# A change to a kernel

A Trainium2 kernel in raw Bass for eight cores. Each change is traced through the code before it is run; then its result is given, and at the end why.

## The inputs

From the reference program:

~~~python
D_MODEL = 1024
BATCH = 8
SEQ = 2048
DEPTH = 4
DEC_BATCH = 128
DEC_SEQ = 1
N_MIXERS = 2
N_POOL_LAYERS = (DEPTH + 1) // 2
N_GMLP_LAYERS = DEPTH // 2
POOL_WINDOWS = (2, 4, 8, 16)
POOL_GROUP = D_MODEL // len(POOL_WINDOWS)
POOL_BUF = max(POOL_WINDOWS) - 1
CHUNK = 128
GMLP_GROUPS = 8
GMLP_WIDTH = D_MODEL
GMLP_GC = GMLP_WIDTH // GMLP_GROUPS
D_FF = ((8 * D_MODEL // 3 + 255) // 256) * 256
EPS = 1e-6
def setup_inputs(seed: int = 0) -> dict:
    key = jax.random.key(seed)
    ks = jax.random.split(key, 24)
    D, F = D_MODEL, D_FF
    nrm = lambda k, shape, s: jax.random.normal(k, shape, jnp.float32) * s
    return {
        "x_prompt": nrm(ks[0], (BATCH, SEQ, D), 1.0),
        "x_sample": nrm(ks[1], (DEC_BATCH, DEC_SEQ, D), 1.0),
        "state_pool": nrm(ks[2], (N_POOL_LAYERS, DEC_BATCH, POOL_BUF, D), 1.0),
        "c_prompt": nrm(ks[3], (BATCH, D), 1.0),
        "c_sample": nrm(ks[4], (DEC_BATCH, D), 1.0),
        "w_ada": nrm(ks[5], (DEPTH, D, 6 * D), 0.5 * D ** -0.5),
        "b_ada": nrm(ks[6], (DEPTH, 6 * D), 0.02),
        "norm_mix": 1.0 + nrm(ks[7], (DEPTH, D), 0.05),
        "norm_ffn": 1.0 + nrm(ks[8], (DEPTH, D), 0.05),
        "norm_final": 1.0 + nrm(ks[9], (D,), 0.05),
        "pool_w_grp": nrm(ks[10], (N_POOL_LAYERS, len(POOL_WINDOWS), POOL_GROUP, POOL_GROUP), POOL_GROUP ** -0.5),
        "pool_scale": 1.0 + nrm(ks[11], (N_POOL_LAYERS, D), 0.1),
        "pool_w_out": nrm(ks[12], (N_POOL_LAYERS, D, D), D ** -0.5),
        "gmlp_w_in": nrm(ks[13], (N_GMLP_LAYERS, D, 2 * GMLP_WIDTH), D ** -0.5),
        "gmlp_ln_g": 1.0 + nrm(ks[14], (N_GMLP_LAYERS, GMLP_WIDTH), 0.05),
        "gmlp_ln_b": nrm(ks[15], (N_GMLP_LAYERS, GMLP_WIDTH), 0.02),
        "gmlp_w_s": nrm(ks[16], (N_GMLP_LAYERS, GMLP_GROUPS, CHUNK, CHUNK), CHUNK ** -0.5),
        "gmlp_b_s": 1.0 + nrm(ks[17], (N_GMLP_LAYERS, GMLP_GROUPS, CHUNK), 0.05),
        "gmlp_w_out": nrm(ks[18], (N_GMLP_LAYERS, GMLP_WIDTH, D), GMLP_WIDTH ** -0.5),
        "ffn_w_gate": nrm(ks[19], (DEPTH, D, F), D ** -0.5),
        "ffn_w_up": nrm(ks[20], (DEPTH, D, F), D ** -0.5),
        "ffn_w_down": nrm(ks[21], (DEPTH, F, D), F ** -0.5),
    }
~~~

## The kernel

This version passes the check below. Parts that the changes do not touch are left out, as marked.

~~~python
import dataclasses
from contextlib import ExitStack
from typing import Callable
import numpy as np
import concourse.bass as bass
import concourse.mybir as mybir
from concourse.bass_utils import run_bass_kernel_spmd
F32 = mybir.dt.float32
BF16 = mybir.dt.bfloat16
AF = mybir.ActivationFunctionType
ALU = mybir.AluOpType
D = 1024
FF = 2816
# ... lines 14 to 20 left out
class Signal:
# ... lines 22 to 24 left out
        self.after = {}
        self.known = False
    def up(self, *event, by=1):
        self.value += by
        self.after[event] = self.value
        return self.handle, by
    def at(self, *event):
        return self.handle, self.after[event] if self.known else 0
    def last(self):
        return self.handle, max(self.after.values(), default=0)
class Waits:
    def __init__(self, engine):
        self.engine = engine
        self.seen = {}
    def wait_ge(self, handle, value):
        if self.seen.get(handle.name, 0) < value:
            self.engine.wait_ge(handle, value)
            self.seen[handle.name] = value
# ... lines 43 to 47 left out
class Ring:
    def __init__(self, n):
        self.n = n
        self.next = 0
        self.place = {}
        self.owner = [None] * n
        self.freed = {}
        self.earlier = {}
        self.kept = set()
    def take(self, owner, freed, n=1, keep=False):
        if owner in self.place:
            return self.place[owner]
# ... lines 60 to 63 left out
        self.place[owner] = p
        before = []
        for q in range(n):
# ... lines 67 to 70 left out
            if keep:
                self.kept.add(p + q)
        self.earlier[owner] = before
        return p
    def drop(self, owner):
        self.kept.discard(self.place[owner])
# ... lines 77 to 79 left out
class Stages:
# ... lines 81 to 102 left out
    down: Callable = skip
# ... lines 104 to 108 left out
class Cfg:
    def __init__(self, SEQ=2048, DEPTH=4):
# ... lines 111 to 117 left out
        self.order = [self.SB] + list(range(self.SB))
# ... lines 119 to 124 left out
def cv_layout(DEPTH):
    NPOOL = (DEPTH + 1) // 2
    NG = max(DEPTH // 2, 1)
    segs = [("b_ada", DEPTH * 48), ("norm_mix", DEPTH * 8), ("norm_ffn", DEPTH * 8),
# ... lines 129 to 135 left out
def walk(p, cfg, plan):
    order, SB = cfg.order, cfg.SB
    ada = {"layer": 0, "next": 0}
    def load(tile):
        plan.get(tile)
# ... lines 141 to 143 left out
    def ada_pop(n=1):
        for _ in range(n):
            i, t = ada["layer"], ada["next"]
            if i >= cfg.DEPTH:
                return
            load(("ada", i, t))
            p.ada_tile(i, t)
            free(("ada", i, t))
# ... lines 152 to 155 left out
            ada["layer"], ada["next"] = (i + 1, 0) if t == 23 else (i, t + 1)
    def ada_need(i, m):
        while ada["layer"] < cfg.DEPTH and (ada["layer"], ada["next"]) <= (i, 4 * m + 3):
            ada_pop()
    def ada_ahead(i, n):
        if ada["layer"] <= i:
            ada_pop(n)
    def pipeline(stages, i):
        for step in range(len(order) + len(stages) - 1):
            if i is not None:
                ada_ahead(i, 2)
            for k, stage in enumerate(stages):
                if 0 <= step - k < len(order):
                    stage(order[step - k])
# ... lines 170 to 184 left out
    def outproj(i):
        def stage(b):
            if b == order[0]:
# ... lines 188 to 191 left out
            if b == order[-1]:
# ... lines 193 to 195 left out
    def pool(i):
        late = []
        def stage(b):
            if b == order[0]:
# ... lines 200 to 216 left out
            if b == order[-1]:
# ... lines 218 to 245 left out
    def down(i, gi):
        grp = cfg.ffn_groups[gi]
        def stage(b):
            if b == order[0]:
                ada_need(i, 5)
                for t in grp:
                    load(("down", i, t))
            p.down(i, gi, b)
            if b == order[-1]:
                for t in grp:
                    free(("down", i, t))
        return stage
    def ffn(i):
        for gi, grp in enumerate(cfg.ffn_groups):
# ... lines 260 to 266 left out
            if gi < len(cfg.ffn_groups) - 1:
                for b in order:
                    down(i, gi)(b)
                ada_ahead(i + 1, 1)
        return down(i, len(cfg.ffn_groups) - 1)
    def final(b):
        for tt in cfg.tiles(b) if cfg.blocks[b].n_p else ["s"]:
# ... lines 274 to 278 left out
    before = xload
# ... lines 280 to 296 left out
        before = ffn(i)
    pipeline([before, norm_a("fin"), final], None)
class Plan:
    def __init__(self, cfg, sg):
        self.cfg, self.sg = cfg, sg
# ... lines 302 to 306 left out
        self.before = {}
# ... lines 308 to 310 left out
    def get(self, tile):
        if tile not in self.slot:
            s = self.unused.pop(0)
            self.slot[tile] = s
            self.previous[tile] = self.holder.get(s)
            self.holder[s] = tile
    def put(self, tile):
        if tile not in self.ended:
            self.ended.add(tile)
            self.unused.append(self.slot[tile])
    def use(self, region, owner, signal, *event):
        if (region, owner) not in self.before:
            self.before[(region, owner)] = self.freed.get(region)
# ... lines 324 to 327 left out
    def xload(self, tt):
        if tt not in self.stage:
            self.stage[tt] = len(self.stage) % 2
        last = ("xin", tt, 0 if tt == "s" else 1)
        for region in (("R0a", "R0b"), ("R1",))[self.stage[tt]]:
            self.use(region, ("x", tt), self.sg.acc, *last)
# ... lines 334 to 339 left out
    def z(self, i, tt):
        last = ("mix", i, min(tt + 1, self.cfg.NTT - 1), 1)
        self.use(("R2a", "R2b", "R3")[tt % 3], ("z", i, tt), self.sg.acc, *last)
# ... lines 343 to 366 left out
        if tt not in self.out:
# ... lines 368 to 370 left out
class Signals:
    def __init__(self, nc, stack):
        def new(name):
            return Signal(stack.enter_context(nc.semaphore(name)))
        self.acc = new("acc")
# ... lines 376 to 379 left out
        self.slot_in = [new("slot_in%d" % s) for s in range(NSLOT)]
# ... lines 381 to 390 left out
        self.cond_new = new("cond_new")
# ... lines 392 to 394 left out
        self.h_new = new("h_new")
# ... lines 396 to 399 left out
        self.ones_new = new("ones_new")
        self.colv_new = new("colv_new")
        self.mod_new = new("mod_new")
        self.amod_new = new("amod_new")
        self.xv_new = new("xv_new")
# ... lines 405 to 421 left out
            s.value = 0
            s.known = True
    def every(self):
        return ([self.acc, self.sq_read, self.y_read, self.consts_in, self.pmat_in, self.scale_in, self.ws_in,
                 self.cb_in, self.out_hist, self.out_np, self.out_ns, self.out_v, self.cond_new, self.xa_new,
                 self.sq_new, self.rstd_new, self.h_new, self.za_new, self.ln_new, self.v_new, self.ya_new,
                 self.ones_new, self.colv_new, self.mod_new, self.amod_new, self.xv_new, self.x_new, self.gated,
                 self.t_new, self.hs_new, self.grp_scaled, self.zv_new, self.pl_new, self.row_new, self.ws_new,
                 self.stat_new, self.vn_new, self.wk_new, self.prod, self.y_new, self.yv_new]
                + self.slot_in + self.x_in + self.hist_in + self.out_y)
def last_read(cfg, tile):
# ... lines 433 to 439 stand in the diff
        "u": ("u", i, 2 * t + 1, end),
        "gate": ("gate", i, t, 1, end),
        "up": ("up", i, t, 1, end),
        "down": ("down", i, t // 4, end, 7),
    }[kind]
def build_program(cfg):
    SEQ, DEPTH, NTT, TOK = cfg.SEQ, cfg.DEPTH, cfg.NTT, cfg.TOK
    blocks, order, SB = cfg.blocks, cfg.order, cfg.SB
    NPOOL = (DEPTH + 1) // 2
    NG = max(DEPTH // 2, 1)
    nc = bass.Bass("TRN2", target_bir_lowering=False)
    def din(name, shape):
        return nc.dram_tensor(name, list(shape), F32, kind="ExternalInput").ap()
    def dout(name, shape):
        return nc.dram_tensor(name, list(shape), F32, kind="ExternalOutput").ap()
# ... lines 455 to 460 left out
    w_ada = din("w_ada", [DEPTH, D, 6 * D])
    b_ada = din("b_ada", [DEPTH, 6 * D])
    norm_mix = din("norm_mix", [DEPTH, D])
    norm_ffn = din("norm_ffn", [DEPTH, D])
# ... lines 465 to 476 left out
    ffn_w_down = din("ffn_w_down", [DEPTH, FF, D])
# ... lines 478 to 482 left out
    segs, cvoff, NCV = cv_layout(DEPTH)
    NCVT = (NCV + 127) // 128
    st = ExitStack()
    def sb(name, shape, dt):
        return st.enter_context(nc.sbuf_tensor(name, list(shape), dt))
    xT = sb("xT", [128, 8, TOK], F32)
    hT = sb("hT", [128, 8, TOK], BF16)
    wk = sb("wk", [128, 8, TOK], BF16)
    wsl = sb("wsl", [128, NSLOT, 2048], BF16)
    mod = sb("mod", [128, 2, 48, 17], F32)
    Amod = sb("Amod", [128, 2, 2, 8, 17], F32)
    colv = sb("colv", [128, NCVT * 128], F32)
    cstt = sb("cstt", [128, NCST], F32)
    ones_m = sb("ones_m", [128, 128], BF16)
    ones_1 = sb("ones_1", [128, 128], BF16)
    scT = sb("scT", [128, 8, 17], BF16)
    rstd = sb("rstd", [128, 2, 512], F32)
    tmp = sb("tmp", [128, 3, 512], F32)
    sq = sb("sq", [128, 3, 512], BF16)
    hs32 = sb("hs32", [128, 8, 16], F32)
    hlast = sb("hlast", [128, 8, 16], F32)
    t16 = sb("t16", [128, 8, 16], F32)
    t16b = sb("t16b", [128, 2, 16], F32)
    small = sb("small", [128, 64], F32)
    ws00 = sb("ws00", [128, 8], F32)
    bs0 = sb("bs0", [128, 8], F32)
    vnT = sb("vnT", [128, 8, 16], F32)
# ... lines 510 to 515 stand in the diff
    R1 = arena[:, 1056:2080]
    R2 = arena[:, 2112:3136]
    R3 = arena[:, 3168:3680]
    stage = [R0, R1]
    zt = [R2[:, 0:512].bitcast(BF16), R2[:, 512:1024].bitcast(BF16), R3.bitcast(BF16)]
    vt = [R2[:, 0:512].bitcast(BF16), R2[:, 512:1024].bitcast(BF16), arena[:, 0:512].bitcast(BF16)]
    wss = R0.rearrange("p (g s) -> p g s", g=8)
    WsT = R3.bitcast(BF16).rearrange("p (g t) -> p g t", g=8)
    hist = [wk[:, 6 + t, 0:2048].bitcast(F32) for t in range(2)]
    ident = cstt[:, 0:128]
    maskT = cstt[:, 128:256]
    sel = cstt[:, 320:352]
    E0 = cstt[:, 352:480]
    sg = Signals(nc, st)
    plan = Plan(cfg, sg)
    banks = Ring(8)
    sq_ring = Ring(3)
    tmp_ring = Ring(3)
    rstd_ring = Ring(2)
# ... lines 535 to 540 stand in the diff
        return wsl[:, plan.slot[tile], :].rearrange("p (j n) -> p j n", j=2)
    def wgroups(tile):
        return wsl[:, plan.slot[tile], :].rearrange("p (g k n) -> p g k n", g=4, k=2)
    def span(b):
        return slice(blocks[b].c0, blocks[b].c0 + blocks[b].n)
    def x_written(kind, c, b):
        if kind != "in":
            return [sg.x_new.at(kind, c, b)]
        past = []
        if blocks[b].n_p:
            past.append((sg.xa_new if c < 4 else sg.xv_new).at(cfg.tiles(b)[-1]))
        if blocks[b].sample:
# ... lines 553 to 557 left out
        i, wh = key
# ... lines 559 to 567 left out
    def tensor_program(pe):
        w = Waits(pe)
        def bank(owner, *freed, keep=False):
            p = banks.take(owner, freed, len(freed), keep)
            for signal, event in banks.earlier[owner]:
                w.wait_ge(*signal.at(*event))
            return p
        def weights(tile):
            w.wait_ge(*sg.slot_in[plan.slot[tile]].at(tile))
        def start():
            w.wait_ge(*sg.consts_in.last())
            for t in range(NCVT):
                n = min(128, NCV - t * 128)
                p = bank(("cv", t), (sg.colv_new, (t,)))
                pe.transpose(ps[:, p, 0:n], R3[0:n, t * 128:(t + 1) * 128], ident[0:n, 0:n]).then_inc(
                    *sg.acc.up("cv", t))
            p = bank(("cc",), (sg.cond_new, (0,)))
            for c in range(8):
# ... lines 586 to 601 stand in the diff
            if tt == "s":
                p = bank(("xin", tt, 0), (sg.xv_new, (tt,)))
                w.wait_ge(*sg.x_in[q].at(tt))
                for c in range(8):
                    ins = pe.transpose(ps[:, p, c * 16:(c + 1) * 16], stage[q][0:NS, c * 128:(c + 1) * 128],
                                       ident[0:NS, 0:NS])
                ins.then_inc(*sg.acc.up("xin", tt, 0))
                return
            p = bank(("xin", tt), (sg.xa_new, (tt,)), (sg.xv_new, (tt,)))
            w.wait_ge(*sg.x_in[q].at(tt))
            for half in range(2):
                for c in range(4):
                    ins = pe.transpose(ps[:, p + half, c * 128:(c + 1) * 128],
                                       stage[q][:, (4 * half + c) * 128:(4 * half + c + 1) * 128], ident)
                ins.then_inc(*sg.acc.up("xin", tt, half))
        def norm_a(key, b):
            n = blocks[b].n
            p = bank(("norm", key, b), (sg.rstd_new, (key, b, 0)), keep=True)
            w.wait_ge(*sg.ones_new.last())
            for c in range(8):
                q = sq_ring.place.get(("norm", key, b, c), 0)
                w.wait_ge(*sg.sq_new.at("norm", key, b, c))
                ins = pe.matmul(ps[:, p, 0:n], ones_m[:, :], sq[:, q, 0:n], start=c == 0, stop=c == 7)
# ... lines 625 to 627 left out
        def norm_b(i, wh, b):
            banks.drop(("norm", (i, wh), b))
        def row_out(owner, src, ready):
            p = bank(owner, (sg.row_new, owner), (sg.row_new, owner))
            w.wait_ge(*ready)
            for c in range(8):
                ins = pe.transpose(ps[0:16, p + c // 4, (c % 4) * 128:(c % 4 + 1) * 128], src[:, c, :], ident)
            ins.then_inc(*sg.acc.up(*owner))
        def pool_sample(i):
            tile = ("grp", i, 0)
            p = bank(("hist", i), (sg.pl_new, (i, 7)))
# ... lines 639 to 646 left out
            p = bank(("mix", i, "s"), (sg.wk_new, ("mix", i, "s")))
            weights(tile)
            w.wait_ge(*sg.grp_scaled.at(i, 1))
            w.wait_ge(*sg.pl_new.at(i, 7))
            for g in range(4):
                for oc in range(2):
                    ch = 2 * g + oc
                    for k in range(2):
                        ins = pe.matmul(ps[:, p, ch * 16:(ch + 1) * 16],
# ... lines 656 to 658 left out
        def pool_z(i, tt):
            tile = ("grp", i, 0)
            p = bank(("z", i, tt), (sg.za_new, (i, tt)), (sg.zv_new, (i, tt)))
            weights(tile)
            w.wait_ge(*sg.grp_scaled.at(i, 1))
            for g in range(4):
                w.wait_ge(*sg.h_new.at(i, 0, 2 * g + 1, h_tile(tt)))
# ... lines 666 to 671 left out
        def pool_mix(i, tt):
            z, zp = zt[tt % 3], zt[(tt - 1) % 3]
            w.wait_ge(*sg.pmat_in.last())
            for quad in range(2):
                p = bank(("mix", i, tt, quad), (sg.wk_new, ("mix", i, tt, quad)))
                w.wait_ge(*(sg.zv_new if quad else sg.za_new).at(i, tt))
                for ci in range(4):
                    c = 4 * quad + ci
                    wi = c // 2
                    kind = 0 if tt else 8
                    ins = pe.matmul(ps[:, p, ci * 128:(ci + 1) * 128], z[:, c * 128:(c + 1) * 128],
                                    pmat[:, (kind + wi) * 128:(kind + wi + 1) * 128], start=True, stop=tt == 0)
# ... lines 684 to 687 left out
        def pool_last(i):
            row_out(("np", i), hlast, sg.h_new.at("last", i, 7))
        def gmlp_prep(i):
            p = bank(("ws0", i), (sg.ws_new, (i, "w")))
            w.wait_ge(*sg.ws_in.at(i))
            pe.matmul(ps[:, p, 0:8], E0, R0[:, 0:1024:128], start=True, stop=True).then_inc(*sg.acc.up("ws0", i))
            for half in range(2):
                p = bank(("wst", i, half), (sg.ws_new, (i, "t", 4 * half + 3)))
# ... lines 696 to 698 left out
            for half in range(2):
                p = bank(("cb", i, half), (sg.ws_new, (i, "c", 4 * half + 3)))
# ... lines 701 to 705 left out
        def v_acc(i, tt, c0, npart):
            p = bank(("v", i, tt), (sg.v_new, (i, tt)), (sg.v_new, (i, tt)))
            for t in range(4):
                weights(("v", i, t))
                for k in range(8):
                    w.wait_ge(*sg.h_new.at(i, 0, k, h_tile(tt)))
                    ins = pe.matmul(ps[0:npart, p + t // 2, (t % 2) * 256:(t % 2 + 1) * 256],
                                    hT[:, k, c0:c0 + npart], wcols(("v", i, t))[:, k, :], start=k == 0, stop=k == 7)
# ... lines 714 to 717 left out
        def v_mix(i, tt):
            p = bank(("vmix", i, tt), (sg.wk_new, ("vmix", i, tt, 3)), (sg.wk_new, ("vmix", i, tt, 7)))
# ... lines 720 to 726 left out
        def v_sample(i):
            v_acc(i, "s", SEQ, NS)
            p = bank(("vz", i), (sg.vn_new, (i, 7)))
# ... lines 730 to 734 left out
        def u_tile(i, t):
            for oc2 in range(2):
                oc = 2 * t + oc2
                for b in order:
                    n = blocks[b].n
                    p = bank(("u", i, oc, b), (sg.prod, ("u", i, oc, b)))
                    weights(("u", i, t))
                    for k in range(8):
                        w.wait_ge(*sg.h_new.at(i, 0, k, b))
                        ins = pe.matmul(ps[:, p, 0:n], wcols(("u", i, t))[:, k, oc2 * 128:(oc2 + 1) * 128],
                                        hT[:, k, span(b)], start=k == 0, stop=k == 7)
                    ins.then_inc(*sg.acc.up("u", i, oc, b))
        def outproj(i, b):
            n = blocks[b].n
            for oc in range(8):
                tile = ("out", i, oc // 2)
                p = bank(("out", i, b, oc), (sg.x_new, (("mix", i), oc, b)))
                weights(tile)
                for k in range(8):
                    w.wait_ge(*mix_written(i, k, b))
                    ins = pe.matmul(ps[:, p, 0:n], wcols(tile)[:, k, (oc % 2) * 128:(oc % 2 + 1) * 128],
                                    wk[:, k, span(b)], start=k == 0, stop=k == 7)
                ins.then_inc(*sg.acc.up("out", i, b, oc))
        def gate_up(i, gi, t):
            for fc in range(2):
                for b in order:
                    n = blocks[b].n
                    pg = bank(("gate", i, t, fc, b), (sg.sq_new, ("silu", i, t, fc, b)))
                    weights(("gate", i, t))
                    for k in range(8):
                        w.wait_ge(*sg.h_new.at(i, 1, k, b))
                        ins = pe.matmul(ps[:, pg, 0:n], wcols(("gate", i, t))[:, k, fc * 128:(fc + 1) * 128],
                                        hT[:, k, span(b)], start=k == 0, stop=k == 7)
                    ins.then_inc(*sg.acc.up("gate", i, t, fc, b))
                    pu = bank(("up", i, t, fc, b), (sg.prod, ("ffn", i, t, fc, b)))
                    weights(("up", i, t))
                    for k in range(8):
                        ins = pe.matmul(ps[:, pu, 0:n], wcols(("up", i, t))[:, k, fc * 128:(fc + 1) * 128],
                                        hT[:, k, span(b)], start=k == 0, stop=k == 7)
                    ins.then_inc(*sg.acc.up("up", i, t, fc, b))
        def down(i, gi, b):
            grp = cfg.ffn_groups[gi]
            n, nk = blocks[b].n, 2 * len(grp)
            for oc in range(8):
                p = bank(("down", i, gi, b, oc), (sg.x_new, (("ffn", i, gi), oc, b)))
                for kk in range(nk):
                    tile = ("down", i, grp[kk // 2])
                    weights(tile)
                    w.wait_ge(*sg.prod.at("ffn", i, grp[kk // 2], kk % 2, b))
                    ins = pe.matmul(ps[:, p, 0:n], wrows(tile)[:, kk % 2, oc * 128:(oc + 1) * 128],
                                    wk[:, kk, span(b)], start=kk == 0, stop=kk == nk - 1)
                ins.then_inc(*sg.acc.up("down", i, gi, b, oc))
        def final(b):
            banks.drop(("norm", "fin", b))
            for tt in cfg.parts(b):
                npart = NS if tt == "s" else 128
                here = (sg.ya_new if plan.by_act(tt) else sg.yv_new, (tt,))
                p = bank(("y", tt), here, here)
                for c in range(8):
                    q = tmp_ring.place.get(("y", tt, c), 0)
# ... lines 795 to 800 left out
        walk(Stages(start=start, ada_tile=ada_tile, xload=xload, norm_a=norm_a, norm_b=norm_b,
                    pool_sample=pool_sample, pool_z=pool_z, pool_mix=pool_mix, pool_last=pool_last,
                    gmlp_prep=gmlp_prep, v_rows=v_rows, v_mix=v_mix, v_sample=v_sample, u_tile=u_tile,
                    outproj=outproj, gate_up=gate_up, down=down, final=final), cfg, plan)
    def scalar_program(act):
        w = Waits(act)
        def start():
            w.wait_ge(*sg.acc.at("cc"))
            p = banks.place.get(("cc",), 0)
            act.activation(out=scT[:, :, :], in_=ps[:, p, 0:136].rearrange("p (c n) -> p c n", c=8),
                           func=AF.Silu).then_inc(*sg.cond_new.up(0))
        def xload(tt):
            if tt == "s":
                return
            p = banks.place.get(("xin", tt), 0)
            w.wait_ge(*sg.acc.at("xin", tt, 0))
# ... lines 817 to 832 left out
        def norm_rstd(key, b, reader):
            n = blocks[b].n
            p = banks.place.get(("norm", key, b), 0)
# ... lines 836 to 839 left out
            w.wait_ge(*sg.ones_new.last())
            act.activation(out=rstd[:, r, 0:n], in_=ps[:, p, 0:n], func=AF.Ln, bias=epsc[:, :],
                           scale=1.0).then_inc(*sg.rstd_new.up(key, b, 0))
            w.wait_ge(*sg.rstd_new.at(key, b, 0))
            act.activation(out=rstd[:, r, 0:n], in_=rstd[:, r, 0:n], func=AF.Exp,
                           scale=-0.5).then_inc(*sg.rstd_new.up(key, b, 1))
        def norm_b(i, wh, b):
            blk = blocks[b]
            last = (sg.hs_new, (i, wh, 7)) if blk.sample else (sg.t_new, (i, wh, 7, b))
            norm_rstd((i, wh), b, last)
            for c in range(8):
                sh = mod[:, i % 2, 24 * wh + c, 0:1]
# ... lines 852 to 858 stand in the diff
                        if c == 0 and i >= 2:
                            w.wait_ge(*sg.acc.at("np", i - 2))
                        act.activation(out=hlast[:, c, :], in_=tmp[:, q, blk.n_p - 16:blk.n_p], func=AF.Identity,
                                       bias=sh, scale=1.0).then_inc(*sg.h_new.up("last", i, c))
                if blk.sample:
                    w.wait_ge(*sg.hs_new.at(i, wh, c))
                    act.copy(out=hT[:, c, SEQ:SEQ + NS], in_=hs32[:, c, :]).then_inc(*sg.h_new.up(i, wh, c, b))
        def pool_z(i, tt):
            p = banks.place.get(("z", i, tt), 0)
            for past in plan.earlier(("R2a", "R2b", "R3")[tt % 3], ("z", i, tt)):
                w.wait_ge(*past)
            w.wait_ge(*sg.acc.at("z", i, tt, 0))
            act.copy(out=zt[tt % 3][:, 0:512], in_=ps[:, p, :]).then_inc(*sg.za_new.up(i, tt))
        def ln_rstd(i, tt, npart, o):
            w.wait_ge(*sg.stat_new.at(i, tt, "mean"))
            w.wait_ge(*sg.ones_new.last())
# ... lines 875 to 879 left out
        def v_norm(i, tt, npart, out):
            o = 16 * plan.stats(tt)
            p = banks.place.get(("v", i, tt), 0)
# ... lines 883 to 898 left out
        def gate_up(i, gi, t):
            for fc in range(2):
                for b in order:
                    n = blocks[b].n
                    p = banks.place.get(("gate", i, t, fc, b), 0)
# ... lines 904 to 907 left out
        def final(b):
            last = cfg.parts(b)[-1]
            norm_rstd("fin", b, (sg.y_new, (last, 7)))
            for tt in cfg.parts(b):
                if plan.by_act(tt):
                    npart = NS if tt == "s" else 128
                    p = banks.place.get(("y", tt), 0)
                    q = plan.out[tt]
                    for region in (("R0a", "R0b"), ("R1",))[q]:
                        for past in plan.earlier(region, ("y", tt)):
                            w.wait_ge(*past)
                    w.wait_ge(*sg.acc.at("y", tt))
                    act.copy(out=stage[q][0:npart, :].rearrange("p (a n) -> p a n", a=2),
                             in_=ps[0:npart, p:p + 2, :]).then_inc(*sg.ya_new.up(tt))
        walk(Stages(start=start, xload=xload, norm_a=norm_a, norm_b=norm_b, pool_z=pool_z, v_rows=v_rows,
                    v_sample=v_sample, gate_up=gate_up, final=final), cfg, plan)
    def vector_program(dve):
        w = Waits(dve)
        def start():
# ... lines 927 to 956 stand in the diff
                p = banks.place.get(("xin", tt), 0)
                dve.tensor_copy(out=xT[:, 4:8, tt * 128:(tt + 1) * 128],
                                in_=ps[:, p + 1, :].rearrange("p (c n) -> p c n", c=4)).then_inc(*sg.xv_new.up(tt))
        def tmp_slot(owner, *freed):
            q = tmp_ring.take(owner, freed)
            for signal, event in tmp_ring.earlier[owner]:
                w.wait_ge(*signal.at(*event))
            return q
        def norm_b(i, wh, b):
# ... lines 966 to 972 stand in the diff
                A = Amod[:, i % 2, wh, c, :]
                last_h = i % 2 == 0 and wh == 0 and blk.c0 + blk.n_p == SEQ
                read = (sg.h_new, ("last", i, c)) if last_h else (sg.h_new, (i, wh, c, b))
                if blk.sample:
                    read = (sg.hs_new, (i, wh, c))
                q = tmp_slot((i, wh, c, b), read)
                if blk.n_p:
                    dve.scalar_tensor_tensor(out=tmp[:, q, 0:blk.n_p], in0=xT[:, c, blk.c0:blk.c0 + blk.n_p],
                                             scalar=A[:, 0:1], in1=rstd[:, r, 0:blk.n_p], op0=ALU.mult,
                                             op1=ALU.mult).then_inc(*sg.t_new.up(i, wh, c, b))
                if blk.sample:
                    n_p = blk.n_p
                    dve.tensor_tensor(out=tmp[:, q, n_p:n_p + NS], in0=xT[:, c, SEQ:SEQ + NS],
                                      in1=rstd[:, r, n_p:n_p + NS], op=ALU.mult).then_inc(*sg.t_new.up(i, wh, c, "s1"))
                    w.wait_ge(*sg.t_new.at(i, wh, c, "s1"))
# ... lines 988 to 994 stand in the diff
                        w.wait_ge(*sg.acc.at("ns", i))
                    dve.tensor_tensor(out=hs32[:, c, :], in0=tmp[:, q, n_p:n_p + NS],
                                      in1=mod[:, i % 2, 24 * wh + c, 1:17],
                                      op=ALU.add).then_inc(*sg.hs_new.up(i, wh, c))
# ... lines 999 to 1005 stand in the diff
                                  op=ALU.mult).then_inc(*sg.gated.up(kind, oc, b))
                w.wait_ge(*sg.gated.at(kind, oc, b))
                dve.tensor_tensor(out=xT[:, oc, SEQ:SEQ + NS], in0=t16b[:, oc % 2, :], in1=xT[:, oc, SEQ:SEQ + NS],
                                  op=ALU.add).then_inc(*sg.x_new.up(kind, oc, b))
            else:
                dve.scalar_tensor_tensor(out=xT[:, oc, span(b)], in0=ps[:, p, 0:blk.n], scalar=g[:, 0:1],
                                         in1=xT[:, oc, span(b)], op0=ALU.mult,
                                         op1=ALU.add).then_inc(*sg.x_new.up(kind, oc, b))
        def outproj(i, b):
            for oc in range(8):
                w.wait_ge(*sg.acc.at("out", i, b, oc))
                for past in x_written(x_of_norm((i, 0)), oc, b):
                    w.wait_ge(*past)
                x_update(("mix", i), i, 2, b, oc, banks.place.get(("out", i, b, oc), 0))
        def down(i, gi, b):
            for oc in range(8):
                w.wait_ge(*sg.acc.at("down", i, gi, b, oc))
                for past in x_written(("ffn", i, gi - 1) if gi else ("mix", i), oc, b):
                    w.wait_ge(*past)
                x_update(("ffn", i, gi), i, 5, b, oc, banks.place.get(("down", i, gi, b, oc), 0))
        def pool_weights(i):
            w.wait_ge(*sg.slot_in[plan.slot[("grp", i, 0)]].at(("grp", i, 0)))
            w.wait_ge(*sg.scale_in.at(i))
            gv = wgroups(("grp", i, 0))
            for k in range(2):
                dve.tensor_tensor(out=gv[:, :, k, :], in0=gv[:, :, k, :], in1=R1.rearrange("p (g n) -> p g n", g=4),
                                  op=ALU.mult).then_inc(*sg.grp_scaled.up(i, k))
        def row_out(region, owner):
            row = {"R1": R1, "R0a": R0}[region]
            p = banks.place.get(owner, 0)
# ... lines 1036 to 1038 left out
            dve.tensor_copy(out=row[0:16, :].rearrange("p (a n) -> p a n", a=2),
                            in_=ps[0:16, p:p + 2, :]).then_inc(*sg.row_new.up(*owner))
        def pool_sample(i):
            p = banks.place.get(("hist", i), 0)
            w.wait_ge(*sg.acc.at("hist", i))
            w.wait_ge(*sg.hs_new.at(i, 0, 7))
            for c in range(8):
                win = WINDOWS[c // 2]
                dve.tensor_scalar(out=t16[:, c, :], in0=hs32[:, c, :], scalar1=1.0 / win - 1.0, scalar2=None,
                                  op0=ALU.mult).then_inc(*sg.pl_new.up(i, c, "t"))
                w.wait_ge(*sg.pl_new.at(i, c, "t"))
                dve.scalar_tensor_tensor(out=pl16[:, c, :], in0=ps[:, p, c * 16:(c + 1) * 16], scalar=1.0 / win,
                                         in1=t16[:, c, :], op0=ALU.mult, op1=ALU.add).then_inc(*sg.pl_new.up(i, c))
            row_out("R1", ("ns", i))
            w.wait_ge(*sg.acc.at("mix", i, "s"))
            dve.tensor_copy(out=wk[:, :, SEQ:SEQ + NS],
                            in_=ps[:, banks.place.get(("mix", i, "s"), 0), 0:128].rearrange(
                                "p (c n) -> p c n", c=8)).then_inc(*sg.wk_new.up("mix", i, "s"))
        def pool_z(i, tt):
            p = banks.place.get(("z", i, tt), 0)
# ... lines 1059 to 1062 left out
        def pool_mix(i, tt):
            for quad in range(2):
                p = banks.place.get(("mix", i, tt, quad), 0)
# ... lines 1066 to 1071 left out
        def gmlp_prep(i):
# ... lines 1073 to 1076 left out
            dve.tensor_copy(out=ws00[:, :], in_=ps[:, banks.place.get(("ws0", i), 0), 0:8]).then_inc(
# ... lines 1078 to 1080 left out
            w.wait_ge(*sg.consts_in.last())
            for g in range(8):
                p = banks.place.get(("wst", i, g // 4), 0)
                w.wait_ge(*sg.acc.at("wst", i, g // 4))
                dve.tensor_tensor(out=WsT[:, g, :], in0=ps[:, p, (g % 4) * 128:(g % 4 + 1) * 128], in1=maskT,
                                  op=ALU.mult).then_inc(*sg.ws_new.up(i, "t", g))
            w.wait_ge(*sg.ws_new.at(i, "b"))
            for g in range(8):
                p = banks.place.get(("cb", i, g // 4), 0)
                w.wait_ge(*sg.acc.at("cb", i, g // 4))
                dve.scalar_tensor_tensor(out=R1[:, g * 128:(g + 1) * 128], in0=ps[:, p, (g % 4) * 128:(g % 4 + 1) * 128],
                                         scalar=cvcol("gmlp_ln_b", j * 8 + g), in1=R1[:, g * 128:(g + 1) * 128],
                                         op0=ALU.mult, op1=ALU.add).then_inc(*sg.ws_new.up(i, "c", g))
        def ln_stats(i, tt, npart):
            o = 16 * plan.stats(tt)
            p = banks.place.get(("v", i, tt), 0)
# ... lines 1097 to 1108 left out
            dve.tensor_scalar(out=small[0:npart, o + 14:o + 15], in0=small[0:npart, o + 12:o + 13],
                              scalar1=small[0:npart, o + 13:o + 14], scalar2=-1.0, op0=ALU.mult,
                              op1=ALU.mult).then_inc(*sg.stat_new.up(i, tt, "bias"))
        def v_rows(i, tt):
            ln_stats(i, tt, 128)
        def v_mix(i, tt):
            w.wait_ge(*sg.ws_new.at(i, "c", 7))
            for g in range(8):
                p = banks.place.get(("vmix", i, tt), 0) + g // 4
                w.wait_ge(*sg.acc.at("vmix", i, tt, g // 4))
                dve.scalar_tensor_tensor(out=wk[:, g, tt * 128:(tt + 1) * 128],
                                         in0=ps[:, p, (g % 4) * 128:(g % 4 + 1) * 128],
                                         scalar=cvcol("gmlp_ln_g", (i // 2) * 8 + g),
                                         in1=R1[:, g * 128:(g + 1) * 128], op0=ALU.mult,
                                         op1=ALU.add).then_inc(*sg.wk_new.up("vmix", i, tt, g))
        def v_sample(i):
            j = i // 2
            ln_stats(i, "s", NS)
            p = banks.place.get(("vz", i), 0)
            w.wait_ge(*sg.acc.at("vz", i))
            for g in range(8):
                dve.tensor_scalar(out=vnT[:, g, :], in0=ps[:, p, g * 16:(g + 1) * 16],
                                  scalar1=cvcol("gmlp_ln_g", j * 8 + g), scalar2=cvcol("gmlp_ln_b", j * 8 + g),
                                  op0=ALU.mult, op1=ALU.add).then_inc(*sg.vn_new.up(i, g))
# ... lines 1133 to 1135 left out
            for g in range(8):
                dve.tensor_scalar(out=wk[:, g, SEQ:SEQ + NS], in0=vnT[:, g, :], scalar1=ws00[:, g:g + 1],
                                  scalar2=bs0[:, g:g + 1], op0=ALU.mult, op1=ALU.add).then_inc(
                    *sg.wk_new.up("vmix", i, "s", g))
        def u_tile(i, t):
            for oc in (2 * t, 2 * t + 1):
                for b in order:
# ... lines 1143 to 1148 left out
                    dve.tensor_tensor(out=wk[:, oc, span(b)], in0=ps[:, banks.place.get(("u", i, oc, b), 0), 0:n],
                                      in1=wk[:, oc, span(b)], op=ALU.mult).then_inc(*sg.prod.up("u", i, oc, b))
        def gate_up(i, gi, t):
            for fc in range(2):
                wc = 2 * cfg.ffn_groups[gi].index(t) + fc
                for b in order:
# ... lines 1155 to 1157 left out
                    dve.tensor_tensor(out=wk[:, wc, span(b)], in0=ps[:, banks.place.get(("up", i, t, fc, b), 0), 0:n],
                                      in1=sq[:, sq_ring.place.get(("silu", i, t, fc, b), 0), 0:n],
                                      op=ALU.mult).then_inc(*sg.prod.up("ffn", i, t, fc, b))
        def final(b):
            r = rstd_ring.place.get(("fin", b), 0)
            for tt in cfg.parts(b):
                npart = NS if tt == "s" else 128
                t0 = SEQ if tt == "s" else tt * 128
                for c in range(8):
# ... lines 1167 to 1171 left out
                    dve.scalar_tensor_tensor(out=tmp[:, q, 0:npart], in0=xT[:, c, t0:t0 + npart],
                                             scalar=cvcol("norm_final", c),
                                             in1=rstd[:, r, t0 - blocks[b].c0:t0 - blocks[b].c0 + npart], op0=ALU.mult,
                                             op1=ALU.mult).then_inc(*sg.y_new.up(tt, c))
                if not plan.by_act(tt):
                    p = banks.place.get(("y", tt), 0)
# ... lines 1178 to 1184 left out
        walk(Stages(start=start, ada_tile=ada_tile, ada_scale=ada_scale, xload=xload, norm_b=norm_b,
                    outproj=outproj, down=down, pool_weights=pool_weights, pool_sample=pool_sample, pool_z=pool_z,
                    pool_mix=pool_mix, pool_last=pool_last, gmlp_prep=gmlp_prep, v_rows=v_rows, v_mix=v_mix,
                    v_sample=v_sample, u_tile=u_tile, gate_up=gate_up, final=final), cfg, plan)
    def gpsimd_program(pool):
        w = Waits(pool)
        def load(tile):
            kind, i, t = tile
            s = plan.slot[tile]
            if plan.previous[tile] is not None:
                w.wait_ge(*sg.acc.at(*last_read(cfg, plan.previous[tile])))
            if kind == "grp":
                for g in range(4):
# ... lines 1198 to 1209 stand in the diff
                    "gate": (ffn_w_gate[i], t * 256),
                    "up": (ffn_w_up[i], t * 256),
                }[kind]
                pool.dma_start(out=wcols(tile), in_=src[:, c0:c0 + 256].rearrange(
                    "(k p) n -> p k n", p=128)).then_inc(*sg.slot_in[s].up(tile, by=16))
        def load_pmat():
            pool.dma_start(out=pmat[:, :], in_=pmat_d[:, :]).then_inc(*sg.pmat_in.up(0, by=16))
        walk(Stages(load=load, load_pmat=load_pmat), cfg, plan)
    def sync_program(sync):
        w = Waits(sync)
        srcs = {
            "b_ada": b_ada.rearrange("l (r p) -> (l r) p", p=128),
            "norm_mix": norm_mix.rearrange("l (r p) -> (l r) p", p=128),
            "norm_ffn": norm_ffn.rearrange("l (r p) -> (l r) p", p=128),
# ... lines 1224 to 1228 left out
        def start():
            sync.dma_start(out=cstt[:, :], in_=cst[:, :]).then_inc(*sg.consts_in.up("cst", by=16))
            for name, nrows in segs:
                o, done = cvoff[name], 0
                while done < nrows:
                    t, p0 = divmod(o + done, 128)
                    n = min(nrows - done, 128 - p0)
                    sync.dma_start(out=R3[p0:p0 + n, t * 128:(t + 1) * 128],
                                   in_=srcs[name][done:done + n, :]).then_inc(*sg.consts_in.up(name, done, by=16))
                    done += n
            sync.dma_start(out=R2[0:1 + NS, :], in_=cc[:, :]).then_inc(*sg.consts_in.up("cc", by=16))
        def xload(tt):
# ... lines 1241 to 1244 left out
            if tt == "s":
                sync.dma_start(out=stage[q][0:NS, :], in_=xs[:, :]).then_inc(*sg.x_in[q].up(tt, by=16))
            else:
                sync.dma_start(out=stage[q], in_=xp[tt * 128:(tt + 1) * 128, :]).then_inc(*sg.x_in[q].up(tt, by=16))
        def pool_prep(i):
            if i:
                w.wait_ge(*sg.acc.at("down", i - 1, 1, order[-1], 7))
            for t in range(2):
                sync.dma_start(out=hist[t][0:120, :],
                               in_=sp[i // 2, 8 * t:8 * t + 8].rearrange("b t d -> (b t) d")).then_inc(
                    *sg.hist_in[t].up(i, by=16))
        def pool_weights(i):
            for past in plan.earlier("R1", ("scale", i)):
                w.wait_ge(*past)
            sync.dma_start(out=R1, in_=pool_scale[i // 2].partition_broadcast(128)).then_inc(
                *sg.scale_in.up(i, by=16))
        def pool_sample(i):
            w.wait_ge(*sg.row_new.at("ns", i))
            sync.dma_start(out=nps[i // 2, :, PB - 1, :], in_=R1[0:16, :]).then_inc(*sg.out_ns.up(i, by=16))
        def pool_last(i):
            w.wait_ge(*sg.row_new.at("np", i))
            sync.dma_start(out=npp[i // 2, :, :], in_=R1[1:16, :]).then_inc(*sg.out_np.up(i, by=16))
        def gmlp_prep(i):
# ... lines 1268 to 1270 left out
            sync.dma_start(out=wss, in_=gmlp_w_s[i // 2].rearrange("g t s -> t g s")).then_inc(
                *sg.ws_in.up(i, by=16))
            for past in plan.earlier("R1", ("cb", i)):
                w.wait_ge(*past)
            sync.dma_start(out=R1, in_=gmlp_b_s[i // 2].rearrange("g t -> (g t)").partition_broadcast(128)).then_inc(
                *sg.cb_in.up(i, by=16))
        def v_sample(i):
            w.wait_ge(*sg.row_new.at("nv", i))
            sync.dma_start(out=ncv[i // 2, :, :], in_=R0[0:16, :]).then_inc(*sg.out_v.up(i, by=16))
        def history():
            for j in range(NPOOL):
                sync.dma_start(out=nps[j, :, 0:PB - 1, :], in_=sp[j, :, 1:PB, :]).then_inc(*sg.out_hist.up(j, by=16))
        def final(b):
            for tt in cfg.parts(b):
                q = plan.out[tt]
                w.wait_ge(*(sg.ya_new if plan.by_act(tt) else sg.yv_new).at(tt))
                if tt == "s":
                    sync.dma_start(out=ys[:, :], in_=stage[q][0:NS, :]).then_inc(*sg.out_y[q].up(tt, by=16))
                else:
                    sync.dma_start(out=yp[tt * 128:(tt + 1) * 128, :], in_=stage[q]).then_inc(
                        *sg.out_y[q].up(tt, by=16))
# ... lines 1292 to 1294 left out
        for out in (sg.out_hist, sg.out_np, sg.out_ns, sg.out_v, sg.out_y[0], sg.out_y[1]):
            w.wait_ge(*out.last())
# ... lines 1297 to 1307 left out
def make_cst():
    c = np.zeros((128, NCST), np.float32)
# ... lines 1310 to 1322 left out
def make_pmat():
    m = np.zeros((128, 12 * 128), np.float32)
# ... lines 1325 to 1335 left out
_WNAMES = ("w_ada", "b_ada", "norm_mix", "norm_ffn", "norm_final", "pool_w_grp", "pool_scale", "pool_w_out",
           "gmlp_w_in", "gmlp_ln_g", "gmlp_ln_b", "gmlp_w_s", "gmlp_b_s", "gmlp_w_out",
           "ffn_w_gate", "ffn_w_up", "ffn_w_down")
# ... lines 1339 to 1371 left out
~~~

## The check

Each version is built for the chip and then run in the instruction-level simulator with its race detector on. The run must end, and the outputs must be finite and agree with the reference within bounds. A version can fail by a data race, a semaphore race, a deadlock, NaN or inf, wrong values, a read of memory that it has not written, or a refusal by the build. The simulator fills memory that was never written with NaN and refuses most reads of bytes that still belong to an earlier tile.

## Change 1, to the kernel above

~~~diff
--- before.py
+++ after.py
@@ -433,7 +433,7 @@
     kind, i, t = tile
     end = cfg.order[-1]
     return {
-        "ada": ("ada", i, 2 * t + 1),
+        "ada": ("ada", i, t),
         "grp": ("z", i, cfg.NTT - 1, 1),
         "out": ("out", i, end, 2 * t + 1),
         "v": ("v", i, "s", t // 2),
@@ -510,6 +510,7 @@
     arena = sb("arena", [128, 3680], F32)
     epsc = sb("epsc", [128, 1], F32)
     pmat = sb("pmat_sb", [128, 12 * 128], BF16)
+    zeros = sb("zeros", [128, 136], BF16)
     pl16 = sb("pl16", [128, 8, 16], BF16)
     ps = st.enter_context(nc.psum_tensor("ps", [128, 8, 512], F32))
     R0 = arena[:, 0:1024]
@@ -535,6 +536,9 @@
     def cvcol(name, row):
         o = cvoff[name] + row
         return colv[:, o:o + 1]
+    def cvcols(name, row):
+        o = cvoff[name] + row
+        return colv[:, o:o + 8].unsqueeze(2).broadcast_to([128, 8, 17])
     def wcols(tile):
         return wsl[:, plan.slot[tile], :].rearrange("p (k n) -> p k n", k=8)
     def wrows(tile):
@@ -586,16 +590,20 @@
                 ins = pe.transpose(ps[:, p, c * 17:(c + 1) * 17], R2[0:17, c * 128:(c + 1) * 128], ident[0:17, 0:17])
             ins.then_inc(*sg.acc.up("cc"))
         def ada_tile(i, t):
-            tile = ("ada", i, t)
-            for oc in range(2):
-                ch = 2 * t + oc
-                p = bank(("ada", i, ch), (sg.mod_new, (i, ch)))
-                weights(tile)
-                w.wait_ge(*sg.cond_new.at(0))
-                for k in range(8):
-                    ins = pe.matmul(ps[:, p, 0:17], wcols(tile)[:, k, oc * 128:(oc + 1) * 128], scT[:, k, :],
-                                    start=k == 0, stop=k == 7)
-                ins.then_inc(*sg.acc.up("ada", i, ch))
+            tile, m, quarter = ("ada", i, t), t // 4, t % 4
+            p = bank(("ada", i, m), (sg.mod_new, (i, m)), keep=True)
+            weights(tile)
+            w.wait_ge(*sg.cond_new.at(0))
+            if quarter == 0:
+                w.wait_ge(*sg.ones_new.last())
+                pe.matmul(ps[:, p, 0:136], ones_m[:, :], zeros[:, :], start=True, stop=False)
+            for j in range(2):
+                for oc in range(8):
+                    ins = pe.matmul(ps[:, p, oc * 17:(oc + 1) * 17], wrows(tile)[:, j, oc * 128:(oc + 1) * 128],
+                                    scT[:, 2 * quarter + j, :], start=False, stop=quarter == 3 and j == 1 and oc == 7)
+            ins.then_inc(*sg.acc.up("ada", i, t))
+            if quarter == 3:
+                banks.drop(("ada", i, m))
         def xload(tt):
             q = plan.stage[tt]
             w.wait_ge(*sg.consts_in.last())
@@ -852,7 +860,7 @@
                 if blk.n_p:
                     q = tmp_ring.place.get((i, wh, c, b), 0)
                     w.wait_ge(*sg.t_new.at(i, wh, c, b))
-                    w.wait_ge(*sg.mod_new.at(i, 24 * wh + 7))
+                    w.wait_ge(*sg.mod_new.at(i, 3 * wh))
                     act.activation(out=hT[:, c, blk.c0:blk.c0 + blk.n_p], in_=tmp[:, q, 0:blk.n_p], func=AF.Identity,
                                    bias=sh, scale=1.0).then_inc(*sg.h_new.up(i, wh, c, b))
                     if i % 2 == 0 and wh == 0 and blk.c0 + blk.n_p == SEQ:
@@ -927,30 +935,33 @@
             dve.memset(ones_m[:, :], 1.0 / 1024.0).then_inc(*sg.ones_new.up(0))
             dve.memset(ones_1[:, :], 1.0).then_inc(*sg.ones_new.up(1))
             dve.memset(epsc[:, :], EPS).then_inc(*sg.ones_new.up(2))
+            dve.memset(zeros[:, :], 0.0).then_inc(*sg.ones_new.up(3))
             for t in range(NCVT):
                 n = min(128, NCV - t * 128)
                 w.wait_ge(*sg.acc.at("cv", t))
                 dve.tensor_copy(out=colv[:, t * 128:t * 128 + n],
                                 in_=ps[:, banks.place.get(("cv", t), 0), 0:n]).then_inc(*sg.colv_new.up(t))
         def ada_tile(i, t):
-            for ch in (2 * t, 2 * t + 1):
-                if i >= 2:
-                    w.wait_ge(*sg.h_new.at(i - 2, 1, 7, order[-1]))
-                w.wait_ge(*sg.colv_new.last())
-                w.wait_ge(*sg.acc.at("ada", i, ch))
-                dve.tensor_scalar(out=mod[:, i % 2, ch, :], in0=ps[:, banks.place.get(("ada", i, ch), 0), 0:17],
-                                  scalar1=cvcol("b_ada", i * 48 + ch), scalar2=None,
-                                  op0=ALU.add).then_inc(*sg.mod_new.up(i, ch))
+            if t % 4 < 3:
+                return
+            m = t // 4
+            if i >= 2:
+                w.wait_ge(*sg.h_new.at(i - 2, 1, 7, order[-1]))
+            w.wait_ge(*sg.colv_new.last())
+            w.wait_ge(*sg.acc.at("ada", i, t))
+            p = banks.place.get(("ada", i, m), 0)
+            dve.tensor_tensor(out=mod[:, i % 2, 8 * m:8 * m + 8, :],
+                              in0=ps[:, p, 0:136].rearrange("p (c n) -> p c n", c=8),
+                              in1=cvcols("b_ada", i * 48 + 8 * m), op=ALU.add).then_inc(*sg.mod_new.up(i, m))
         def ada_scale(i, wh):
-            w.wait_ge(*sg.mod_new.at(i, 24 * wh + 15))
-            for c in range(8):
-                dve.tensor_scalar(out=Amod[:, i % 2, wh, c, :], in0=mod[:, i % 2, 24 * wh + 8 + c, :], scalar1=1.0,
-                                  scalar2=cvcol("norm_ffn" if wh else "norm_mix", i * 8 + c), op0=ALU.add,
-                                  op1=ALU.mult).then_inc(*sg.amod_new.up(i, wh, c))
+            w.wait_ge(*sg.mod_new.at(i, 3 * wh + 1))
+            dve.scalar_tensor_tensor(out=Amod[:, i % 2, wh, :, :], in0=mod[:, i % 2, 24 * wh + 8:24 * wh + 16, :],
+                                     scalar=1.0, in1=cvcols("norm_ffn" if wh else "norm_mix", i * 8), op0=ALU.add,
+                                     op1=ALU.mult).then_inc(*sg.amod_new.up(i, wh))
         def xload(tt):
             w.wait_ge(*sg.acc.at("xin", tt, 0 if tt == "s" else 1))
             if tt == "s":
-                p = banks.place.get(("xin", tt), 0)
+                p = banks.place.get(("xin", tt, 0), 0)
                 dve.tensor_copy(out=xT[:, :, SEQ:SEQ + NS],
                                 in_=ps[:, p, 0:128].rearrange("p (c n) -> p c n", c=8)).then_inc(*sg.xv_new.up(tt))
             else:
@@ -966,7 +977,7 @@
             blk = blocks[b]
             r = rstd_ring.place.get(((i, wh), b), 0)
             w.wait_ge(*sg.rstd_new.at((i, wh), b, 1))
-            w.wait_ge(*sg.amod_new.at(i, wh, 7))
+            w.wait_ge(*sg.amod_new.at(i, wh))
             for c in range(8):
                 for past in x_written(x_of_norm((i, wh)), c, b):
                     w.wait_ge(*past)
@@ -988,7 +999,7 @@
                     dve.tensor_tensor(out=tmp[:, q, n_p:n_p + NS], in0=tmp[:, q, n_p:n_p + NS], in1=A[:, 1:17],
                                       op=ALU.mult).then_inc(*sg.t_new.up(i, wh, c, "s2"))
                     w.wait_ge(*sg.t_new.at(i, wh, c, "s2"))
-                    w.wait_ge(*sg.mod_new.at(i, 24 * wh + 7))
+                    w.wait_ge(*sg.mod_new.at(i, 3 * wh))
                     if c == 0 and (i or wh):
                         w.wait_ge(*sg.h_new.at(*((i, 0) if wh else (i - 1, 1)), 7, b))
                     if c == 0 and wh and i % 2 == 0:
@@ -999,7 +1010,7 @@
         def x_update(kind, i, m, b, oc, p):
             blk = blocks[b]
             g = mod[:, i % 2, 8 * m + oc, :]
-            w.wait_ge(*sg.mod_new.at(i, 8 * m + oc))
+            w.wait_ge(*sg.mod_new.at(i, m))
             if blk.sample:
                 n_p = blk.n_p
                 dve.tensor_tensor(out=t16b[:, oc % 2, :], in0=ps[:, p, n_p:n_p + NS], in1=g[:, 1:17],
@@ -1198,12 +1209,13 @@
                     pool.dma_start(out=wgroups(tile)[:, g, :, :],
                                    in_=pool_w_grp[i // 2, g].rearrange("(k p) n -> p k n", p=128)).then_inc(
                         *sg.slot_in[s].up(tile, by=16))
-            elif kind == "down":
-                pool.dma_start(out=wrows(tile), in_=ffn_w_down[i, t * 256:(t + 1) * 256, :].rearrange(
-                    "(j p) n -> p j n", p=128)).then_inc(*sg.slot_in[s].up(tile, by=16))
+            elif kind in ("down", "ada"):
+                src = ffn_w_down[i, t * 256:(t + 1) * 256, :] if kind == "down" else w_ada[
+                    i, (t % 4) * 256:(t % 4 + 1) * 256, (t // 4) * 1024:(t // 4 + 1) * 1024]
+                pool.dma_start(out=wrows(tile), in_=src.rearrange("(j p) n -> p j n", p=128)).then_inc(
+                    *sg.slot_in[s].up(tile, by=16))
             else:
                 src, c0 = {
-                    "ada": (w_ada[i], t * 256),
                     "out": (gmlp_w_out[i // 2] if i % 2 else pool_w_out[i // 2], t * 256),
                     "v": (gmlp_w_in[i // 2], 1024 + t * 256),
                     "u": (gmlp_w_in[i // 2], t * 256),
~~~

### Trace

**Step 1. Hunks in order.**
- `last_read`: the "ada" entry names `("ada", i, t)` instead of `("ada", i, 2 * t + 1)`. It gates reuse of a `wsl` slot.
- New SBUF tensor `zeros`, [128, 136] BF16.
- New helper `cvcols`: eight columns of `colv`, repeated 17 times.
- PE `ada_tile`: one kept bank per `(i, m)`, a zeroing matmul, 16 accumulating matmuls per tile, one `acc` increment per tile, and a drop at quarter 3.
- ACT `norm_b`: `mod_new` index becomes `3 * wh`.
- DVE: memset of `zeros`, `ada_tile` only at `t % 4 == 3`, `ada_scale` as one instruction, and the sample bank in `xload` read under `("xin", tt, 0)`.
- DVE `norm_b` and `x_update`: new `amod_new` and `mod_new` indices.
- GpSimd `load`: "ada" tiles become 256 rows by 1024 columns, loaded through `wrows`.

**Step 2. Slot reuse.** Is `("ada", i, t)` incremented for every t, after the tile's last read? `ins.then_inc(*sg.acc.up("ada", i, t))` stands outside the `if quarter` tests, so t = 0, 1, ..., 23 each get one. It rides on the last of 16 matmuls, and the Trainium skill states that matmuls complete in program order. The load into a reused slot therefore waits for all its reads.

**Step 3. Weight addressing.** Take t = 0: rows 0:256, columns 0:1024. The `"(j p) n -> p j n"` view is [128, 2, 1024], and `wrows` is 2 × 1024 of the 2048 elements. With `quarter` 0, j pairs with `scT[:, 0]` and `scT[:, 1]`, that is, input rows 0:128 and 128:256.
For t = 14, m = 3 and quarter = 2: rows 512:768, columns 3072:4096, and `scT` 4 and 5. For t = 23: rows 768:1024, columns 5120:6144, and `scT` 6 and 7.
Output oc is column block 8m + oc of the old channel numbering. Four quarters by two j give all eight contraction blocks once. The mapping agrees.

**Step 4. PSUM accumulation.** Would eight groups in one bank clear each other's bits? Only the zeroing matmul carries `start=True`. It writes 128 partitions by 136 columns with 0, so the bits of those columns are set in all four quadrants. Every later matmul has `start=False` and lands in `oc * 17:(oc + 1) * 17`, at most 119:136, so it adds. The skill's idiom of a single first_mm per bank is kept. The `stop` flag appears once, and the skill says last_mm has no observable effect. The output is 544 bytes of a 2 KiB bank, and 136 moving columns are below 512.
Between quarters other matmuls run, with their own `start=True`. They clear only their own bank, so the question becomes whether the ring can give this bank away.

**Step 5. The kept bank.** Quarter 0 takes with `keep=True`; quarters 1 to 3 hit `if owner in self.place: return self.place[owner]`. `bank` then repeats the same earlier waits, which `Waits.seen` swallows. `self.kept.add(p + q)` holds the bank until `banks.drop(("ada", i, m))` at quarter 3. The search in lines 60 to 63 is left out; norm banks already rely on it between `norm_a` and `norm_b`.
Could pairs run out? With an ada bank and two norm banks kept, three of eight are blocked. Blocking all seven adjacent pairs of 0..7 needs four, for example 1, 3, 5 and 6 or 7, so a pair remains.

**Step 6. Cycles.** After the drop, a new taker waits for `mod_new` at `(i, m)`. DVE reaches that in the same walk stage, waiting on `acc` of `("ada", i, t)`, already issued by PE, and for i >= 2 on `h_new` of layer i − 2, a wait the earlier version also had at the same place or sooner. While the bank is kept, nobody waits for it. `ada_need` runs until next passes 4m + 3, which is quarter 3 exactly, so no needed m stays half-done. At layer 3 `ada_need(i, 5)` finishes t = 23. No cycle appears.

**Step 7. The new operands on PE.** Who writes `zeros`? The DVE memset with `ones_new.up(3)`. PE waits for `ones_new.last()`, now 4, before the zeroing matmul, which also covers `ones_m`. These memsets precede DVE's first `acc` wait in `start`, so PE cannot stall DVE there. Both matmul operands are BF16 in SBUF.

**Step 8. DVE `ada_tile`.** At t = 3 it waits for `acc` of `("ada", i, 3)`, which orders all four quarters. in0 is the [128, 8, 17] view of PSUM columns 0:136, in1 the broadcast of `colv` columns i * 48 + 8m .. +7, out a matching slice of `mod`. One PSUM input and one SBUF input are legal, starting at partition 0. `colv` is ordered by `colv_new.last()`. Element (c, n) receives the bias of channel 8m + c, as before. `unsqueeze` and `broadcast_to` are builder methods whose code is not printed; the resulting stride-0 inner dimension is an ordinary read pattern.
Overwriting `mod[:, i % 2]` after ACT's reads in layer i − 2 is covered by the retained `h_new` wait.

**Step 9. `ada_scale`.** It reads channels 24wh + 8 .. 24wh + 15, which is m = 3wh + 1, and waits for that event. The result is (mod + 1) × norm, the same formula; both inputs start at partition 0. Its `colv` columns are covered by the wait DVE already made. The call sites in lines 152 to 155 are left out; the walk is unchanged, and the old index 24wh + 15 needed t = 7 or 19, exactly where m = 1 or 4 closes.

**Step 10. Readers of `mod`.** Shift channels 24wh .. +7 are m = 3wh, waited for in ACT and in the DVE sample path. Gates 8m + oc with m = 2 or 5 wait for `(i, m)`. `amod_new.at(i, wh)` matches `up(i, wh)`. No printed wait keeps an old key.

**Step 11. `xload` for the sample.** PE takes `("xin", tt, 0)`; the old lookup missed and fell back on bank 0. The number of banks taken before it has changed, so that fallback could have named another bank. The new key names the bank PE wrote, closing that.

**Step 12. Space.** Printed tensors without `wsl`, taking 3 `colv` tiles and NCST 480, sum to about 178,900 bytes per partition. NSLOT is left out; eight slots add 32,768, giving 211,668. With `zeros`, 272 bytes, that is 211,940 of about 212,800. It fits, though narrowly, if NSLOT is 8.

**Step 13. Weighing.** No counted wait, index or bank disagrees. The riskiest access is the accumulation across four tiles into a bank kept between other work; `keep=True` with the drop only at quarter 3, and the single `start=True`, close it. Residual doubt lies in the unseen ring search, the space margin and the broadcast helpers. The forecast is a pass.

Verdict before the run: it passes the check (chance of passing: 84 in 100).

### Result

The version passed the check. It also gave the right result on a Trainium2 chip.

## Why change 1 passed

A near version failed with a data race:

~~~text
PsumBankConflict: PSUM bank conflict (core 0): PE WRITE(ps) and the earlier DVE READ(ps) both use PSUM bank 0, partitions 0-31, and nothing orders them: the earlier instruction is DVE instruction #11 and engine PE is only synchronized with DVE instructions through #6.
Prior Instruction I-23604 : DVE TensorCopy out=[dt.float32@xT_set+2048:[[16512, 128], [2064, 8], [1, 16]]] in=[dt.float32@ps_set:[[4096, 128], [1, 128]]]  update:S[xv_new]++1
[cut]
~~~

From that version to this one:

~~~diff
--- before.py
+++ after.py
@@ -962,5 +962,5 @@
             w.wait_ge(*sg.acc.at("xin", tt, 0 if tt == "s" else 1))
             if tt == "s":
-                p = banks.place.get(("xin", tt), 0)
+                p = banks.place.get(("xin", tt, 0), 0)
                 dve.tensor_copy(out=xT[:, :, SEQ:SEQ + NS],
                                 in_=ps[:, p, 0:128].rearrange("p (c n) -> p c n", c=8)).then_inc(*sg.xv_new.up(tt))
~~~

The place that could most easily break is the sample branch of DVE `xload`. PE takes that bank with `p = bank(("xin", tt, 0), (sg.xv_new, (tt,)))`, and the ring's freed event covers only the bank PE took. The DVE line must look up the same key; `banks.place.get(("xin", tt, 0), 0)` does. The deciding rule is in the code: `place.get(key, 0)` turns a missed key silently into bank 0.

The near version differs only in that line, with `("xin", tt)`. Its message names the result: the earlier DVE TensorCopy writes `xT_set+2048`, increments `xv_new`, and reads `ps_set` with no offset, so bank 0. A later PE WRITE to bank 0 is synchronized with DVE only through #6, before #11. PE waits for bank 0's recorded owner, not for this stray read.

The passing kernel before the change has the same wrong key. Likely the ring then gave the sample exactly bank 0; the change takes one bank per `(i, m)` instead of one per channel, shifting later placements. The lines of `take` that choose the bank are left out, so that is inferred. The skill says such a collision raises an error and can return wrong data; the near version on a chip: not run.

The accumulation is held by one `start=True` per bank, and by `keep=True` until quarter 3.

The trace in hindsight. Step 11 decided it: it found the missed key, the fallback to bank 0 and why the changed count of takes exposes it. Step 13 ranked the accumulation above this lookup, though the near version failed at the lookup. Step 5 rests on the left-out search in `take`, step 9 on left-out call sites, and step 12 on NSLOT and NCST; its sum recounts to 178,900, 211,668 and 211,940 bytes. The pass settles, for the simulator, the doubts about ring search, space and broadcast helpers; the chip result, given separately, was also right.

To carry over. When a change alters how many ring banks are taken, check that every `place.get(key, 0)` uses exactly the key its producer took, because a missed key reads bank 0 and may have been right only by chance.
